# A change to a kernel

A Trainium2 kernel in Tile for eight cores. Each change is traced through the code before it is run; then its result is given, and at the end why.

## The inputs

From the reference program:

~~~python
D_MODEL = 1024
BATCH = 1
SEQ = 2048
DEPTH = 1
S5_WIDTH = D_MODEL
S5_GROUP = 16
S5_GROUPS = S5_WIDTH // S5_GROUP
S5_STATE = 64
SSD_HEAD_DIM = 64
SSD_WIDTH = D_MODEL
SSD_HEADS = SSD_WIDTH // SSD_HEAD_DIM
SSD_GROUPS = 2
SSD_STATE = 128
SSD_CONV = 4
SSD_CHUNK = 128
SSD_CONV_DIM = SSD_WIDTH + 2 * SSD_GROUPS * SSD_STATE
MIX_WIDTH = S5_WIDTH + SSD_WIDTH
IN_PROJ = S5_WIDTH + SSD_WIDTH + SSD_CONV_DIM + SSD_HEADS
IN_SPLITS = (S5_WIDTH, S5_WIDTH + SSD_WIDTH, S5_WIDTH + SSD_WIDTH + SSD_CONV_DIM)
FFN_HIDDEN = ((8 * D_MODEL + 3 * 256 - 1) // (3 * 256)) * 256
EPS = 1e-6
kernel_name = 'hybrid_s5_ssd_parallel_heads'
_first_inputs = setup_float32
_narrow_inputs = setup_float32
~~~

The reference program's inputs, by name, type and shape, before any split over the cores:

~~~text
x: bfloat16 [1, 2048, 1024]
norm_mix: bfloat16 [1, 1024]
w_in: bfloat16 [1, 1024, 3600]
s5_lam_re: bfloat16 [1, 64, 64]
s5_lam_im: bfloat16 [1, 64, 64]
s5_log_step: bfloat16 [1, 64]
s5_b_re: bfloat16 [1, 64, 64, 16]
s5_b_im: bfloat16 [1, 64, 64, 16]
s5_c_re: bfloat16 [1, 64, 16, 64]
s5_c_im: bfloat16 [1, 64, 16, 64]
s5_d: bfloat16 [1, 1024]
s5_w_glu: bfloat16 [1, 1024, 1024]
s5_b_glu: bfloat16 [1, 1024]
s5_norm: bfloat16 [1, 1024]
ssd_conv_w: bfloat16 [1, 4, 1536]
ssd_conv_b: bfloat16 [1, 1536]
ssd_dt_bias: bfloat16 [1, 16]
ssd_a_log: bfloat16 [1, 16]
ssd_d: bfloat16 [1, 16]
ssd_norm: bfloat16 [1, 1024]
w_out: bfloat16 [1, 2048, 1024]
norm_ffn: bfloat16 [1, 1024]
w_gate: bfloat16 [1, 1024, 2816]
w_up: bfloat16 [1, 1024, 2816]
w_down: bfloat16 [1, 2816, 1024]
norm_final: bfloat16 [1024]
~~~

## The kernel

This version passes the check below.

~~~python
import math
import numpy as np
import concourse.bass as bass
from concourse import mybir
from concourse.kernels.custom_comms.mesh import (
    tile_mesh_allgather_device,
    tile_mesh_alltoall_device,
)
ACT = mybir.ActivationFunctionType
ALU = mybir.AluOpType
F32 = mybir.dt.float32
BF = mybir.dt.bfloat16
ALL = ("core_a", "core_b", "hbm")
GROUPS = [list(range(8))]
EPS = 1e-6
TWO_PI = 2.0 * math.pi
C1 = 6.28125
C2 = TWO_PI - C1
MAGIC = 12582912.0
PI_F = 3.1415925
TURN = 6.283185
NB4 = 17
def input_shard_spec():
    g = (None, ALL, None)
    return {
        "s5_lam_re": g,
        "s5_lam_im": g,
        "s5_log_step": (None, ALL),
        "s5_b_re": (None, ALL, None, None),
        "s5_b_im": (None, ALL, None, None),
        "s5_c_re": (None, ALL, None, None),
        "s5_c_im": (None, ALL, None, None),
        "s5_d": (None, ALL),
    }
def kernel(tc, ins, outs):
    nc = tc.nc
    import ml_dtypes
    out = outs[0]
    V, S, G, T = nc.vector, nc.scalar, nc.gpsimd, nc.tensor
    ar = np.arange(128)
    ident_np = np.eye(128, dtype=np.float32)
    u_np = (ar[:, None] <= ar[None, :]).astype(np.float32)
    sl_np = (ar[:, None] > ar[None, :]).astype(np.float32)
    cbf = nc.inline_tensor(
        np.concatenate([ident_np, u_np, sl_np, np.ones((128, 128), np.float32)], axis=1).astype(ml_dtypes.bfloat16),
        name="const_bf",
    )
    kv = np.zeros((128, 17 + 16 + 128 + 66 + 66), np.float32)
    kv[:, 0:17] = np.arange(17)
    kv[:, 17:33] = 15 - np.arange(16)
    kv[:, 33:161] = np.arange(128)
    top = ar < 64
    o = 161
    for a, b, steps in ((0.25, 0.5, kv[0, 0:17]), (0.5, 0.75, kv[0, 0:17]), (0.25, 0.0, kv[0, 17:33]), (0.5, 0.25, kv[0, 17:33])):
        n = len(steps)
        kv[:, o : o + n] = steps
        kv[:, o + 66 : o + 66 + n] = np.where(top, a, b)[:, None]
        o += n
    cf = nc.inline_tensor(np.concatenate([kv, u_np, np.ones((128, 128), np.float32), sl_np], axis=1), name="const_f")
    NKV = kv.shape[1]
    pt = np.zeros((8, 16), np.float32)
    for r in range(8):
        pt[r, 0:8] = np.arange(8) < r
        pt[r, 8] = r > 0
    ptab = nc.inline_tensor(pt, name="pid_tab")
    pools = []
    order = tc.manual_schedule(engines={mybir.EngineType.PE, mybir.EngineType.Activation, mybir.EngineType.DVE, mybir.EngineType.Pool, mybir.EngineType.SP})
    order.__enter__()
    def sb(name, bufs=1):
        p = tc.sbuf_pool(name=name, bufs=bufs)
        pools.append(p)
        return p.__enter__()
    cst = sb("cst")
    wp = sb("wp", 6)
    act = sb("act")
    prm = sb("prm")
    ps = tc.psum_pool(name="ps", bufs=5)
    psp = ps.__enter__()
    pt_ = tc.psum_pool(name="pst", bufs=2)
    ptp = pt_.__enter__()
    pa_ = tc.psum_pool(name="psa", bufs=1)
    pap = pa_.__enter__()
    def mm():
        return psp.tile([128, 512], F32, name="mm")
    def tp():
        return ptp.tile([128, 1024], BF, name="tp")
    def b4(name, shape=(128, 2, 1024), dt=BF):
        return act.tile(list(shape), dt, name=name, tag="b4", bufs=NB4)
    def c2(name, shape=(128, 1024), dt=BF):
        return act.tile(list(shape), dt, name=name, tag="c2", bufs=5)
    def k1(name):
        return act.tile([128, 256], F32, name=name, tag="k1", bufs=5)
    def take(gen, n):
        for _ in range(n):
            if next(gen, gen) is gen:
                return
    def drain(gen):
        for _ in gen:
            pass
    nhalf = cst.tile([128, 4], F32, name="nhalf")
    G.memset(nhalf[:], -0.5)
    ss = act.tile([128, 3], F32, name="ss")
    G.memset(ss[:], 0.0)
    warm = act.tile([128, 1], F32, name="warm")
    V.memset(warm[:], 0.0)
    hp = prm.tile([128, 1], F32, name="hp")
    V.memset(hp[:], math.pi / 2)
    S.activation(warm[:], warm[:], ACT.Exp)
    wz = act.tile([128, 512], BF, name="wz")
    V.memset(wz[:], 0.0)
    pz_ = mm()
    for _ in range(18):
        T.matmul(pz_[:], wz[:, 0:128], wz[:], start=True, stop=True)
    W3 = b4("W3", (128, 8, 256))
    V.memset(W3[:], 0.0)
    pid = nc.sync.partition_id()
    x = ins["x"]
    xr = cst.tile([128, 2, 1024], BF, name="xr")
    for t in range(2):
        nc.sync.dma_start(out=xr[:, t, :], in_=x[0, bass.ds(pid * 256 + t * 128, 128), :])
    xh = c2("xh", (3, 1024))
    nc.sync.dma_start(out=xh[:], in_=x[0, bass.ds((pid * 256 + 2045) % 2048, 3), :])
    ptb = cst.tile([128, 16], F32, name="ptb")
    nc.sync.dma_start(out=ptb[:], in_=ptab[bass.ds(pid, 1), :].to_broadcast([128, 16]))
    cb = cst.tile([128, 512], BF, name="cb")
    nc.scalar.dma_start(out=cb[:], in_=cbf[:, :])
    ident, umask, slow, ones = cb[:, 0:128], cb[:, 128:256], cb[:, 256:384], cb[:, 384:512]
    off = {"norm_mix": 0, "s5_lam_re": 8, "s5_lam_im": 16, "ssd_conv_w": 24, "ssd_conv_b": 72}
    offB = {"s5_norm": 0, "ssd_norm": 8, "norm_ffn": 16, "s5_b_glu": 24}
    vecA = act.tile([84, 128], BF, name="vecA")
    vecB = act.tile([32, 128], BF, name="vecB")
    def rows(ap):
        return ap.rearrange("(r c) -> r c", c=128)
    nc.scalar.dma_start(out=vecA[0:8, :], in_=rows(ins["norm_mix"][0]))
    for nm in ("s5_lam_re", "s5_lam_im"):
        o = off[nm]
        nc.scalar.dma_start(out=vecA[o : o + 8, :].rearrange("r (d n) -> r d n", d=2), in_=ins[nm][0].unsqueeze(1).to_broadcast([8, 2, 64]))
    stb = prm.tile([128, 8], BF, name="stb")
    nc.gpsimd.dma_start(out=stb[:], in_=ins["s5_log_step"][:, :].to_broadcast([128, 8]))
    nc.gpsimd.dma_start(out=vecA[72:84, :], in_=rows(ins["ssd_conv_b"][0]))
    nc.gpsimd.dma_start(out=vecA[24:72, :], in_=rows(ins["ssd_conv_w"][0].rearrange("k c -> (k c)")))
    cfb = cst.tile([128, NKV + 384], F32, name="cfb")
    nc.gpsimd.dma_start(out=cfb[:], in_=cf[:, :])
    uf, onesf, slf = (cfb[:, NKV + 128 * i : NKV + 128 * i + 128] for i in range(3))
    win = ins["w_in"][0].rearrange("(k p) n -> p k n", p=128)
    wdt = cst.tile([128, 8, 16], BF, name="wdt")
    nc.gpsimd.dma_start(out=wdt[:], in_=win[:, :, 3584:3600])
    rowb = cst.tile([1, 1568], BF, name="rowb")
    nc.gpsimd.dma_start(out=rowb[:, 1536:1552], in_=ins["ssd_dt_bias"][:, :])
    hb = cst.tile([128, 32], BF, name="hb")
    nc.gpsimd.dma_start(out=hb[:, 0:16], in_=ins["ssd_a_log"][:, :].to_broadcast([128, 16]))
    def wtile(src, cols):
        t = wp.tile([128, 8, 512], BF, name="w")
        nc.sync.dma_start(out=t[:, :, 0:cols], in_=src)
        return t
    w_u = [wtile(win[:, :, i * 512 : (i + 1) * 512], 512) for i in range(2)]
    Bp = prm.tile([128, 2, 8, 16], BF, name="Bp")
    for i, nm in enumerate(("s5_b_re", "s5_b_im")):
        for d in range(2):
            nc.sync.dma_start(out=Bp[d * 64 : d * 64 + 64, i], in_=ins[nm][0].rearrange("g p h -> p g h"))
    Cn = prm.tile([128, 2, 128], BF, name="Cn")
    for i, nm in enumerate(("s5_c_re", "s5_c_im")):
        nc.sync.dma_start(out=Cn[:, i, :].rearrange("r (d n) -> r d n", d=2), in_=ins[nm][0].rearrange("g h p -> (g h) p").unsqueeze(1).to_broadcast([128, 2, 64]))
    w_x = [None] * 3
    for i in (2, 0):
        w_x[i] = wtile(win[:, :, 2048 + i * 512 : 2048 + (i + 1) * 512], 512)
    dsk = prm.tile([16, 128], BF, name="dsk")
    nc.sync.dma_start(out=dsk[:], in_=ins["s5_d"][:, :].to_broadcast([16, 128]))
    nc.sync.dma_start(out=rowb[:, 0:1536], in_=ins["ssd_conv_b"][:, :])
    nc.sync.dma_start(out=hb[:, 16:32], in_=ins["ssd_d"][:, :].to_broadcast([128, 16]))
    gates = prm.tile([1, 8, 8], BF, name="gates")
    def gate(i, src):
        nc.sync.dma_start(out=gates[:, i, :], in_=src)
    junk = act.tile([128, 1024], BF, name="junk")
    junk2 = c2("junk2")
    S.activation(junk[:], xr[:, 0, :], ACT.Square, accum_out=ss[:, 0:1])
    V.scalar_tensor_tensor(junk2[:], xr[:, 1, :], 1.0, xr[:, 1, :], ALU.mult, ALU.mult, accum_out=ss[:, 1:2])
    rs = act.tile([128, 3], F32, name="rs")
    pv = tp()
    T.transpose(pv[:, 0:84], vecA[:], ident[0:84, 0:84])
    vt = cst.tile([128, 84], F32, name="vt")
    V.tensor_scalar(rs[:, 0:2], ss[:, 0:2], 1.0 / 1024, EPS, ALU.mult, ALU.add)
    G.tensor_tensor(rs[:, 0:2], rs[:, 0:2], nhalf[:, 0:2], ALU.pow)
    V.tensor_copy(out=vt[:], in_=pv[:, 0:84])
    S.activation(junk[0:3, :], xh[:], ACT.Square, accum_out=ss[0:3, 2:3])
    V.tensor_scalar(rs[0:3, 2:3], ss[0:3, 2:3], 1.0 / 1024, EPS, ALU.mult, ALU.add)
    G.tensor_tensor(rs[0:3, 2:3], rs[0:3, 2:3], nhalf[0:3, 0:1], ALU.pow)
    vt2 = cst.tile([128, 32], F32, name="vt2")
    def vcol(nm, i):
        return vt[:, off[nm] + i : off[nm] + i + 1] if nm in off else vt2[:, offB[nm] + i : offB[nm] + i + 1]
    xn = b4("xn")
    xhn = c2("xhn", (3, 1024))
    for t in range(2):
        V.tensor_scalar(xn[:, t, :], xr[:, t, :], rs[:, t : t + 1], None, ALU.mult)
    xnT = b4("xnT", (128, 8, 260))
    N = {}
    step = prm.tile([128, 8], F32, name="step")
    S.activation(step[:], stb[:], ACT.Exp)
    sph = c2("sph")
    cph = c2("cph")
    def s5_params():
        lr = vt[:, 8:16]
        li = vt[:, 16:24]
        e1 = prm.tile([128, 8], F32, name="e1")
        ang = prm.tile([128, 8], F32, name="ang")
        V.tensor_mul(ang[:], li, step[:])
        V.tensor_mul(e1[:], lr, step[:])
        mag = prm.tile([128, 8, 33], F32, name="mag")
        kvec = cfb[:, 0:33].unsqueeze(1).to_broadcast([128, 8, 33])
        V.tensor_tensor(mag[:], e1[:].unsqueeze(2).to_broadcast([128, 8, 33]), kvec, ALU.mult)
        yield
        S.activation(mag[:], mag[:], ACT.Exp)
        sm = prm.tile([128, 8], F32, name="sm")
        th = prm.tile([128, 8], F32, name="th")
        V.tensor_scalar(sm[:], ang[:], 1.0 / TWO_PI, MAGIC, ALU.mult, ALU.add)
        V.tensor_scalar(sm[:], sm[:], MAGIC, None, ALU.subtract)
        V.scalar_tensor_tensor(th[:], sm[:], -C1, ang[:], ALU.mult, ALU.add)
        yield
        V.scalar_tensor_tensor(th[:], sm[:], -C2, th[:], ALU.mult, ALU.add)
        V.tensor_scalar(th[:], th[:], PI_F, -PI_F, ALU.min, ALU.max)
        tht = prm.tile([128, 8], F32, name="tht")
        V.tensor_scalar(tht[:], th[:], 1.0 / TWO_PI, None, ALU.mult)
        args = prm.tile([128, 8, 66], F32, name="args")
        G.tensor_tensor(args[:], tht[:].unsqueeze(2).to_broadcast([128, 8, 66]), cfb[:, 161:227].unsqueeze(1).to_broadcast([128, 8, 66]), ALU.mult)
        G.tensor_tensor(args[:], args[:], cfb[:, 227:293].unsqueeze(1).to_broadcast([128, 8, 66]), ALU.add)
        yield
        t16 = prm.tile([128, 8], F32, name="t16")
        V.tensor_scalar(t16[:], tht[:], 16.0, None, ALU.mult)
        V.tensor_scalar(sm[:], t16[:], MAGIC, MAGIC, ALU.add, ALU.subtract)
        V.tensor_tensor(t16[:], t16[:], sm[:], ALU.subtract)
        phi = b4("phi", (128, 8, 128), F32)
        prn = b4("prn", (128, 1024), F32)
        pf = phi[:].rearrange("p g c -> p (g c)")
        G.tensor_tensor(phi[:], t16[:].unsqueeze(2).to_broadcast([128, 8, 128]), cfb[:, 33:161].unsqueeze(1).to_broadcast([128, 8, 128]), ALU.mult)
        yield
        af = args[:].rearrange("p a b -> p (a b)")
        rnd = b4("rnd", (128, 528), F32)
        V.tensor_scalar(rnd[:], af, MAGIC, MAGIC, ALU.add, ALU.subtract)
        V.tensor_tensor(af, af, rnd[:], ALU.subtract)
        sc = prm.tile([128, 16, 8], F32, name="sc")
        sn, cs, nr, q0 = (sc[:, i, :] for i in range(4))
        S.activation(warm[:], warm[:], ACT.Silu)
        S.activation(sn, th[:], ACT.Sin)
        S.activation(q0, th[:], ACT.Abs)
        S.activation(cs, q0, ACT.Sin, bias=hp[:], scale=-1.0)
        S.activation(af, af, ACT.Sin, scale=TURN)
        lam = vt[:, 8:24].rearrange("p (a g) -> p a g", a=2)
        den2, den, ee, pr, cc = (sc[:, 4:6, :], sc[:, 6, :], sc[:, 7:10, :], sc[:, 10:14, :], sc[:, 14:16, :])
        V.tensor_mul(den2, lam, lam)
        V.tensor_add(den, den2[:, 0], den2[:, 1])
        V.reciprocal(den, den)
        V.tensor_scalar(prn[:], pf, MAGIC, MAGIC, ALU.add, ALU.subtract)
        G.tensor_tensor(pf, pf, prn[:], ALU.subtract)
        yield
        m1 = mag[:, :, 1]
        V.tensor_tensor(nr, cs, m1, ALU.mult)
        V.tensor_tensor(ee[:, 1], sn, m1, ALU.mult)
        V.tensor_scalar(ee[:, 0:3:2], nr.unsqueeze(1).to_broadcast([128, 2, 8]), 1.0, None, ALU.subtract)
        V.tensor_tensor(pr[:, 0:2], ee[:, 0:2], lam, ALU.mult)
        V.tensor_tensor(pr[:, 2:4], ee[:, 1:3], lam, ALU.mult)
        V.tensor_tensor(cc[:, 0], pr[:, 0], pr[:, 1], ALU.add)
        V.tensor_tensor(cc[:, 1], pr[:, 2], pr[:, 3], ALU.subtract)
        V.tensor_tensor(cc, cc, den.unsqueeze(1).to_broadcast([128, 2, 8]), ALU.mult)
        yield
        S.activation(sph[:], pf, ACT.Sin, scale=TURN)
        S.activation(pf, pf, ACT.Abs)
        S.activation(cph[:], pf, ACT.Sin, bias=hp[:], scale=-TURN)
        yield
        PQ1 = args[:, :, 34:66]
        V.tensor_tensor(PQ1.rearrange("p g (a k) -> p g a k", a=2), PQ1.rearrange("p g (a k) -> p g a k", a=2), mag[:, :, 17:33].unsqueeze(2).to_broadcast([128, 8, 2, 16]), ALU.mult)
        H = prm.tile([128, 2, 8, 16], BF, name="H")
        hq = b4("hq", (128, 2, 8, 32), F32)
        for i in range(2):
            V.tensor_tensor(hq[:, i], PQ1, cc[:, i].unsqueeze(2).to_broadcast([128, 8, 32]), ALU.mult)
        V.tensor_tensor(H[:, 0], hq[:, 0, :, 0:16], hq[:, 1, :, 16:32], ALU.add)
        V.tensor_tensor(H[:, 1], hq[:, 0, :, 16:32], hq[:, 1, :, 0:16], ALU.subtract)
        yield
        PQ = prm.tile([128, 8, 34], BF, name="PQ")
        V.tensor_tensor(PQ[:].rearrange("p g (a k) -> p g a k", a=2), args[:, :, 0:34].rearrange("p g (a k) -> p g a k", a=2), mag[:, :, 0:17].unsqueeze(2).to_broadcast([128, 8, 2, 17]), ALU.mult)
        def cmul(dst, Xe, Ye, A, B, n, op, engs):
            t = b4("cm", (128, 8, n, 16))
            sh = [128, 8, n, 16]
            engs[0].tensor_tensor(dst[:], Xe.unsqueeze(3).to_broadcast(sh), A.unsqueeze(2).to_broadcast(sh), ALU.mult)
            engs[1].tensor_tensor(t[:], Ye.unsqueeze(3).to_broadcast(sh), B.unsqueeze(2).to_broadcast(sh), ALU.mult)
            yield
            V.tensor_tensor(dst[:], dst[:], t[:], op)
            yield
        W1t = N["W1t"] = b4("W1t", (128, 8, 16, 16))
        W2a = N["W2a"] = b4("W2a", (128, 8, 17, 16))
        W2b = N["W2b"] = b4("W2b", (128, 8, 16, 16))
        m16 = N["m16"] = b4("m16", (128, 8, 128), F32)
        Pe, Qe = PQ[:, :, 0:17], PQ[:, :, 17:34]
        N["w2a"] = cmul(W2a, Pe, Qe, Cp[:, 0], Cp[:, 1], 17, ALU.add, (G, G))
        N["w2b"] = cmul(W2b, Qe[:, :, 1:17], Pe[:, :, 1:17], Cp[:, 0], Cp[:, 1], 16, ALU.subtract, (G, V))
        yield from cmul(W1t, H[:, 0], H[:, 1], Bp[:, 0], Bp[:, 1], 16, ALU.add, (V, G))
        S.copy(m16[:], mag[:, :, 16:17].to_broadcast([128, 8, 128]))
        V.memset(m16[:, :, 0:1], 0.0)
        yield
    sp = s5_params()
    take(sp, 1)
    V.tensor_scalar(xhn[:], xh[:], rs[0:3, 2:3], ptb[0:3, 8:9], ALU.mult, ALU.mult)
    diag = act.tile([128, 12, 4, 128], BF, name="diag", tag="s16", bufs=2)
    wcv = vt[:, 24:72].rearrange("p (k j) -> p j k", j=12)
    def tap(j):
        G.tensor_tensor(diag[:, j], ident.unsqueeze(1).to_broadcast([128, 4, 128]), wcv[:, j].unsqueeze(2).to_broadcast([128, 4, 128]), ALU.mult)
    uT = b4("uT", (128, 8, 256))
    pu = [mm() for _ in range(4)]
    def u_first(ks):
        for k in ks:
            for j in range(4):
                T.matmul(pu[j][:, 0:256], w_u[0][:, k, j * 128 : (j + 1) * 128], xnT[:, k, 4:260], start=k == 0, stop=k == 7)
    for k2 in range(4):
        p = tp()
        for kk in range(2):
            for t in range(2):
                k = k2 * 2 + kk
                T.transpose(p[:, kk * 512 + t * 128 : kk * 512 + 128 + t * 128], xn[:, t, k * 128 : (k + 1) * 128], ident)
        S.activation(xnT[:, 2 * k2, 4:260], p[:, 0:256], ACT.Copy, scale=vcol("norm_mix", 2 * k2))
        V.tensor_scalar(xnT[:, 2 * k2 + 1, 4:260], p[:, 512:768], vcol("norm_mix", 2 * k2 + 1), None, ALU.mult)
        if k2:
            u_first((2 * k2 - 2, 2 * k2 - 1))
        take(sp, 1)
    u_first((6, 7))
    for j in (8, 9, 10):
        tap(j)
    def uevac(j, p):
        if j % 2:
            V.tensor_copy(out=uT[:, j, :], in_=p[:, 0:256])
        else:
            S.copy(uT[:, j, :], p[:, 0:256])
    for j in range(4):
        uevac(j, pu[j])
    take(sp, 1)
    for j in range(4, 8):
        p = mm()
        for k in range(8):
            T.matmul(p[:, 0:256], w_u[1][:, k, (j - 4) * 128 : (j - 3) * 128], xnT[:, k, 4:260], start=k == 0, stop=k == 7)
        uevac(j, p)
    uAll = b4("uAll", (128, 8, 256))
    tile_mesh_alltoall_device(tc, uAll[:], uT[:], replica_groups=GROUPS, stream="u")
    gate(0, uAll[0:1, 7, 0:8])
    w_x[1] = wtile(win[:, :, 2048 + 512 : 2048 + 1024], 512)
    w_z = [wtile(win[:, :, 1024 + i * 512 : 1024 + (i + 1) * 512], 512) for i in range(2)]
    for nm, o in offB.items():
        nc.sync.dma_start(out=vecB[o : o + 8, :], in_=rows(ins[nm][0]))
    gfin = cst.tile([128, 1024], BF, name="gfin")
    nc.sync.dma_start(out=gfin[:], in_=ins["norm_final"][:].unsqueeze(0).to_broadcast([128, 1024]))
    wglu = ins["s5_w_glu"][0].rearrange("(k p) n -> p k n", p=128)
    wout = ins["w_out"][0].rearrange("(k p) n -> p k n", p=128)
    w_g = [wtile(wglu[:, :, i * 512 : (i + 1) * 512], 512) for i in range(2)]
    w_ob = [wtile(wout[:, 8:16, i * 512 : (i + 1) * 512], 512) for i in range(2)]
    dtp = act.tile([128, 2, 16], F32, name="dtp")
    dta = act.tile([128, 3, 16], F32, name="dta")
    dtb = act.tile([128, 2, 16], BF, name="dtb")
    dhi = act.tile([128, 2, 16], BF, name="dhi")
    edec = act.tile([128, 112], F32, name="edec")
    wx = act.tile([128, 3, 16], BF, name="wx")
    et0 = act.tile([128, 16], BF, name="et0")
    U16 = mybir.dt.uint16
    PAY = 144
    snd = c2("snd", (128, 8, PAY), U16)
    rcv = c2("rcv", (128, 8, PAY), U16)
    seg = [b4("seg", (128, 16, 128)) for _ in range(2)]
    def decays():
        S.activation(dtp[:].rearrange("p a b -> p (a b)"), pd[:, 0:32], ACT.Softplus)
        ahb = act.tile([128, 16], F32, name="ahb")
        S.activation(ahb[:], hb[:, 0:16], ACT.Exp)
        yield
        for t in range(2):
            V.scalar_tensor_tensor(dta[:, t, :], dtp[:, t, :], -1.0, ahb[:], ALU.mult, ALU.mult)
        V.tensor_copy(out=dhi[:], in_=dta[:, 0:2, :])
        V.tensor_copy(out=dta[:, 2, :], in_=dta[:, 0, :])
        V.tensor_copy(out=dtb[:], in_=dtp[:])
        for c in range(2):
            V.tensor_tensor(seg[c][:], umask.unsqueeze(1).to_broadcast([128, 16, 128]), dhi[:, c, :].unsqueeze(2).to_broadcast([128, 16, 128]), ALU.mult)
        yield
        pc = pap.tile([128, 512], F32, name="acc")
        df = dta[:].rearrange("p a b -> p (a b)")
        T.matmul(pc[:, 0:32], uf, df[:, 0:32], start=True, stop=True, skip_group_check=True)
        T.matmul(pc[:, 64:112], slf, df, start=True, stop=False, skip_group_check=True)
        T.matmul(pc[:, 64:80], onesf, df[:, 16:32], start=False, stop=True, skip_group_check=True)
        T.matmul(pc[:, 32:64], onesf, df[:, 0:32], start=True, stop=True, skip_group_check=True)
        S.activation(edec[:], pc[:, 0:112], ACT.Exp)
        V.tensor_mul(edec[:, 48:64], edec[:, 48:64], edec[:, 32:48])
        V.tensor_mul(wx[:, 0:2, :].rearrange("p a b -> p (a b)"), edec[:, 64:96], dtp[:].rearrange("p a b -> p (a b)"))
        V.tensor_mul(wx[:, 2, :], edec[:, 96:112], dtp[:, 0, :])
        V.tensor_copy(out=et0[:], in_=edec[:, 32:48])
        V.tensor_copy(
            out=snd[:, :, 128:PAY].bitcast(F32).rearrange("p (g s) h -> p g s h", g=2),
            in_=edec[:, 48:64].rearrange("p (g h) -> p g h", g=2).unsqueeze(2).to_broadcast([128, 2, 4, 8]),
        )
        yield
    L = [b4("L", (128, 16, 128)) for _ in range(2)]
    def seg_exp():
        for c in range(2):
            for q in range(4):
                p = mm()
                T.matmul(p[:], slow, seg[c][:, q * 4 : q * 4 + 4, :].rearrange("p a b -> p (a b)"), start=True, stop=True)
                S.activation(L[c][:, q * 4 : q * 4 + 4, :].rearrange("p a b -> p (a b)"), p[:], ACT.Exp)
                if q % 2:
                    yield
    p = tp()
    for k in range(8):
        T.transpose(p[:, k * 4 : k * 4 + 3], xhn[:, k * 128 : (k + 1) * 128], ident[0:3, 0:3])
    V.tensor_tensor(xnT[:, :, 1:4], p[:, 0:32].rearrange("p (k c) -> p k c", c=4)[:, :, 0:3], vt[:, 0:8].unsqueeze(2).to_broadcast([128, 8, 3]), ALU.mult)
    take(sp, 2)
    pd = pap.tile([128, 512], F32, name="acc")
    for t in range(2):
        T.matmul(pd[:, t * 16 : t * 16 + 16], ones[0:1, :], rowb[:, 1536:1552], start=t == 0, stop=False, skip_group_check=True)
        for k in range(8):
            T.matmul(pd[:, t * 16 : t * 16 + 16], xnT[:, k, 4 + t * 128 : 132 + t * 128], wdt[:, k, :], start=False, stop=k == 7, skip_group_check=True)
    dc = decays()
    xbc = act.tile([128, 12, 260], BF, name="xbc", tag="b6", bufs=1)
    uc = b4("uc", (128, 8, 16, 16))
    uv = uAll[:].rearrange("p r (c s) -> p s (r c)", s=16)
    U = b4("U", (128, 2, 8, 128))
    def s5_in():
        for q in range(2):
            p = tp()
            for s in range(8):
                T.transpose(p[:, s * 128 : s * 128 + 128], uv[:, q * 8 + s, :], ident)
            V.tensor_copy(out=uc[:, :, q * 8 : q * 8 + 8, :].rearrange("p g s h -> p s g h"), in_=p[:].rearrange("p (s g h) -> p s g h", s=8, g=8))
            yield
        for hf in range(2):
            p = tp()
            for g in range(8):
                T.transpose(p[:, g * 128 : g * 128 + 128], uc[:, g, hf * 8 : hf * 8 + 8, :].rearrange("p s h -> p (s h)"), ident)
            S.copy(U[:, hf].rearrange("p g c -> p (g c)"), p[:])
            yield
    Cp = prm.tile([128, 2, 8, 16], BF, name="Cp")
    W1a = b4("W1a", (128, 2, 8, 128))
    W1b = b4("W1b", (128, 2, 8, 128))
    def w1_t():
        W1t = N["W1t"]
        for hf in range(2):
            p = tp()
            for g in range(8):
                T.transpose(p[:, g * 128 : g * 128 + 128], W1t[:, g, hf * 8 : hf * 8 + 8, :].rearrange("p s h -> p (s h)"), ident)
            pv2 = p[:].rearrange("p (g r) -> p g r", r=128)
            S.copy(W1a[:, hf], pv2)
            V.tensor_copy(out=W1b[:, hf, :, 0:64], in_=pv2[:, :, 64:128])
            S.mul(W1b[:, hf, :, 64:128], pv2[:, :, 0:64], -1.0)
            yield
    wt = w1_t()
    si = s5_in()
    sx = seg_exp()
    for n, j in enumerate((8, 9, 10, 11, 0, 1, 2, 3, 4, 5, 6, 7)):
        p = mm()
        for k in range(8):
            T.matmul(p[:, 0:259], w_x[j // 4][:, k, (j % 4) * 128 : (j % 4 + 1) * 128], xnT[:, k, 1:260], start=k == 0, stop=k == 7)
        if n == 0:
            p2 = tp()
            for i in range(2):
                T.transpose(p2[:, i * 128 : i * 128 + 128], Cn[:, i, :], ident)
            V.tensor_copy(out=Cp[:].rearrange("p a g h -> p (a g h)"), in_=p2[:, 0:256])
        (V.tensor_copy if n < 4 else S.copy)(out=xbc[:, j, 0:259], in_=p[:, 0:259])
        if n == 0:
            take(sp, 1)
            for t in (11, 0, 1, 2, 3, 4, 5, 6, 7):
                tap(t)
        if n in (0, 8):
            take(dc, 1)
        if n in (3, 4, 6, 7):
            take(si, 1)
        if n == 5:
            drain(sp)
            take(dc, 1)
        if n in (7, 8):
            take(wt, 1)
        if n > 8:
            take(sx, 1)
    drain(sx)
    W1t, W2a, W2b, m16 = (N[i] for i in ("W1t", "W2a", "W2b", "m16"))
    BC = c2("BC", (128, 4, 256))
    def conv_bc():
        for j in range(4):
            p = mm()
            for k in range(4):
                T.matmul(p[:, 0:256], diag[:, 8 + j, k, :], xbc[:, 8 + j, k : k + 256], start=k == 0, stop=k == 3)
            S.activation(BC[:, j, :], p[:, 0:256], ACT.Silu, bias=vcol("ssd_conv_b", 8 + j))
            yield
    wst = b4("wst", (128, 1024), F32)
    tmp = b4("tmp", (128, 1024), F32)
    pcs = b4("pcs", (128, 2, 8, 128))
    G.memset(pcs[:, :, :, 0:1], 0.0)
    def s5_states(q):
        cols = slice(q * 512, q * 512 + 512)
        pa, pb = mm(), mm()
        for w, pp in ((W1a, pa), (W1b, pb)):
            for g4 in range(4):
                g = q * 4 + g4
                for hf in range(2):
                    T.matmul(pp[:, g4 * 128 : g4 * 128 + 128], w[:, hf, g, :], U[:, hf, g, :], start=hf == 0, stop=hf == 1, skip_group_check=True)
        V.tensor_tensor(wst[:, cols], pa[:], cph[:, cols], ALU.mult)
        V.tensor_tensor(tmp[:, cols], pb[:], sph[:, cols], ALU.mult)
        V.tensor_tensor(wst[:, cols], wst[:, cols], tmp[:, cols], ALU.add)
        V.tensor_tensor_scan(wst[:, cols], m16[:].rearrange("p g c -> p (g c)")[:, cols], wst[:, cols], 0.0, ALU.mult, ALU.add)
    def s5_rotate(q):
        cols = slice(q * 512, q * 512 + 512)
        w3 = wst[:, cols].rearrange("p (g c) -> p g c", c=128)
        for i, tb in enumerate((cph, sph)):
            V.tensor_tensor(pcs[:, i, q * 4 : q * 4 + 4, 1:128], w3[:, :, 0:127], tb[:, cols].rearrange("p (g c) -> p g c", c=128)[:, :, 0:127], ALU.mult)
    def hsplit(ap):
        return ap.rearrange("q (h p) -> q p h", p=64)
    def hv(ap):
        return ap.rearrange("q (g p h) -> q g p h", g=2, h=8)
    def hbc(ap):
        return ap.rearrange("q (g h) -> q g h", g=2).unsqueeze(2).to_broadcast([128, 2, 64, 8])
    def ph(ap):
        return ap.rearrange("q (p h) -> q p h", h=8)
    xs = b4("xs")
    def conv_x():
        for c in range(2):
            for h in range(2):
                p = mm()
                T.matmul(p[:], ones[0:1, :], rowb[:, h * 512 : h * 512 + 512], start=True, stop=False, skip_group_check=True)
                for i in range(4):
                    for k in range(4):
                        T.matmul(
                            p[:, i * 128 : (i + 1) * 128],
                            xbc[:, h * 4 + i, c * 128 + k : c * 128 + k + 128],
                            diag[:, h * 4 + i, k, :],
                            start=False,
                            stop=(i == 3 and k == 3),
                            skip_group_check=True,
                        )
                S.activation(ph(xs[:, c, h * 512 : h * 512 + 512]), hsplit(p[:]), ACT.Silu)
                yield
    dskd = prm.tile([16, 8, 16], F32, name="dskd")
    V.tensor_tensor(dskd[:], dsk[:].rearrange("p (g h) -> p g h", h=16), ident[0:16, 0:16].unsqueeze(1).to_broadcast([16, 8, 16]), ALU.mult)
    Kt = b4("Kt", (16, 8, 256))
    zs = b4("zs")
    def zproj():
        for t in range(2):
            for h in range(2):
                p = mm()
                for k in range(8):
                    T.matmul(p[:], xnT[:, k, 4 + t * 128 : 132 + t * 128], w_z[h][:, k, :], start=k == 0, stop=k == 7)
                S.activation(zs[:, t, h * 512 : h * 512 + 512], p[:], ACT.Silu)
                yield
    zp = zproj()
    CBm = act.tile([128, 4, 128], BF, name="CBm")
    t1 = b4("t1")
    def cb_masked():
        for c in range(2):
            p = mm()
            for g in range(2):
                T.matmul(p[:, g * 128 : g * 128 + 128], BC[:, g, c * 128 : c * 128 + 128], BC[:, 2 + g, c * 128 : c * 128 + 128], start=True, stop=True, skip_group_check=True)
            V.tensor_tensor(CBm[:, c * 2 : c * 2 + 2, :], p[:, 0:256].rearrange("p (g l) -> p g l", g=2), umask.unsqueeze(1).to_broadcast([128, 2, 128]), ALU.mult)
        for c in range(2):
            for q in range(4):
                lq = L[c][:, q * 4 : q * 4 + 4, :]
                V.tensor_tensor(lq, lq, CBm[:, c * 2 + q // 2, :].unsqueeze(1).to_broadcast([128, 4, 128]), ALU.mult)
    def ssd_in():
        for c in range(2):
            for g in range(2):
                p = mm()
                for h in range(8):
                    T.matmul(p[:, h * 64 : h * 64 + 64], L[c][:, g * 8 + h, :], ph(xdt[:, c, g * 512 : g * 512 + 512])[:, :, h], start=True, stop=True, skip_group_check=True)
                V.tensor_tensor(hsplit(t1[:, c, g * 512 : g * 512 + 512]), hsplit(p[:]), ph(xsD[:, c, g * 512 : g * 512 + 512]), ALU.add)
            yield
    cx, cbc, w2a, w2b, zp, sd = conv_x(), conv_bc(), N["w2a"], N["w2b"], zproj(), ssd_in()
    take(w2a, 1)
    take(w2b, 1)
    drain(cbc)
    drain(w2a)
    for gp in range(4):
        p = mm()
        for g2 in range(2):
            g = gp * 2 + g2
            T.matmul(p[0:16, g2 * 256 : g2 * 256 + 256], W1t[:, g, 15, :], W2a[:, g, 0:16, :].rearrange("p t h -> p (t h)"), start=True, stop=True, skip_group_check=True)
        pk = p[0:16, :].rearrange("p (g k) -> p g k", k=256)
        gs2 = slice(gp * 2, gp * 2 + 2)
        V.tensor_tensor(Kt[:, gs2, 0:16], pk[:, :, 0:16], dskd[:, gs2, :], ALU.add)
        S.copy(out=Kt[:, gs2, 16:256], in_=pk[:, :, 16:256])
    for s in range(8):
        nc.sync.dma_start(out=W3[s * 16 : s * 16 + 16, :, s * 16 : 256], in_=Kt[:, :, 0 : 256 - 16 * s])
    s5_states(0)
    take(cx, 2)
    s5_states(1)
    take(cx, 2)
    Brm = act.tile([128, 2, 256], BF, name="Brm")
    p = tp()
    for c in range(2):
        for g in range(2):
            T.transpose(p[:, (c * 2 + g) * 128 : (c * 2 + g + 1) * 128], BC[:, g, c * 128 : c * 128 + 128], ident)
    S.copy(Brm[:].rearrange("p a b -> p (a b)"), p[:, 0:512])
    xw = act.tile([128, 3, 1024], BF, name="xw", tag="b6", bufs=1)
    for i, c in enumerate((0, 1)):
        V.tensor_tensor(hv(xw[:, i, :]), hv(xs[:, c, :]), hbc(wx[:, i, :]), ALU.mult)
    xsD = b4("xsD")
    for c in range(2):
        G.tensor_tensor(hv(xsD[:, c, :]), hv(xs[:, c, :]), hbc(hb[:, 16:32]), ALU.mult)
    for g in range(2):
        p = mm()
        for c in range(2):
            T.matmul(p[:], Brm[:, c, g * 128 : g * 128 + 128], xw[:, c, g * 512 : g * 512 + 512], start=c == 0, stop=c == 1)
        S.copy(snd[:, g * 4 : g * 4 + 4, 0:128].bitcast(BF), p[:].rearrange("p (s f) -> p s f", s=4))
    tile_mesh_alltoall_device(tc, rcv[:], snd[:], replica_groups=GROUPS, stream="s")
    G.tensor_tensor(hv(xw[:, 2, :]), hv(xs[:, 0, :]), hbc(wx[:, 2, :]), ALU.mult)
    take(zp, 2)
    drain(w2b)
    for q in range(2):
        s5_rotate(q)
    pvo = b4("pvo", (128, 8, 128))
    G.memset(pvo[:, 0, :], 0.0)
    G.tensor_copy(out=pvo[:, 1, :], in_=rcv[:, 0, 0:128].bitcast(BF))
    ef = b4("ef", (128, 7, 128), F32)
    for r in range(1, 7):
        e_in = ef[:, r - 1, :] if r > 1 else rcv[:, 0, 0:128].bitcast(BF)
        e_out = ef[:, r, :]
        G.tensor_tensor(e_out.rearrange("q (p h) -> q p h", h=8), e_in.rearrange("q (p h) -> q p h", h=8), rcv[:, r, 128:PAY].bitcast(F32).unsqueeze(1).to_broadcast([128, 16, 8]), ALU.mult)
        G.tensor_tensor(e_out, e_out, rcv[:, r, 0:128].bitcast(BF), ALU.add)
    G.tensor_copy(out=pvo[:, 2:8, :], in_=ef[:, 1:7, :])
    prev = b4("prev")
    tile_mesh_alltoall_device(tc, prev[:, 0, :].rearrange("p (s f) -> p s f", s=8), pvo[:], replica_groups=GROUPS, stream="s")
    gate(1, prev[0:1, 0, 0:8])
    w_oa = [wtile(wout[:, 0:8, i * 512 : (i + 1) * 512], 512) for i in range(2)]
    gs = b4("gs", (128, 16, 8, 16))
    gT = b4("gT", (128, 128, 16))
    gA = b4("gA", (128, 8, 256))
    for gp in range(4):
        p = mm()
        for g2 in range(2):
            g = gp * 2 + g2
            o = p[:, g2 * 256 : g2 * 256 + 256]
            T.matmul(o, pcs[:, 0, g, :], W2a[:, g, 1:17, :].rearrange("p t h -> p (t h)"), start=True, stop=False, skip_group_check=True)
            T.matmul(o, pcs[:, 1, g, :], W2b[:, g].rearrange("p t h -> p (t h)"), start=False, stop=False, skip_group_check=True)
            T.matmul(o, U[:, 0, g, :], W3[:, g, :], start=False, stop=False, skip_group_check=True)
            T.matmul(o[:, 128:256], U[:, 1, g, :], W3[:, g, 0:128], start=False, stop=True, skip_group_check=True)
        S.activation(
            gs[:, :, gp * 2 : gp * 2 + 2, :].rearrange("p t g h -> p g t h"),
            p[:].rearrange("p (g t h) -> p g t h", g=2, t=16),
            ACT.Gelu_apprx_tanh,
        )
    cb_masked()
    xdt = b4("xdt")
    for c in range(2):
        V.tensor_tensor(hv(xdt[:, c, :]), hv(xs[:, c, :]), hbc(dtb[:, c, :]), ALU.mult)
    for q in range(2):
        p = tp()
        for t in range(8):
            T.transpose(p[:, t * 128 : t * 128 + 128], gs[:, q * 8 + t].rearrange("p g h -> p (g h)"), ident)
        S.copy(out=gT[:, :, q * 8 : q * 8 + 8].rearrange("p c t -> p t c"), in_=p[:].rearrange("p (t c) -> p t c", t=8))
    tile_mesh_alltoall_device(tc, gA[:], gT[:].rearrange("p (s c) t -> p s (c t)", s=8), replica_groups=GROUPS, stream="g")
    drain(zp)
    pv = tp()
    T.transpose(pv[:, 0:32], vecB[:], ident[0:32, 0:32])
    V.tensor_copy(out=vt2[:], in_=pv[:, 0:32])
    hbg = act.tile([128, 8], F32, name="hbg")
    V.tensor_scalar(hbg[:], vt2[:, 24:32], 0.5, None, ALU.mult)
    S0 = c2("S0")
    for g in range(2):
        p = mm()
        T.matmul(p[:], Brm[:, 0, g * 128 : g * 128 + 128], xw[:, 2, g * 512 : g * 512 + 512], start=True, stop=True)
        S.copy(S0[:, g * 512 : g * 512 + 512], p[:])
    drain(sd)
    yb = b4("yb")
    sy = act.tile([128, 2], F32, name="sy")
    def yoff(c):
        for g in range(2):
            cs_ = slice(g * 512, g * 512 + 512)
            p = mm()
            T.matmul(p[:], BC[:, 2 + g, c * 128 : c * 128 + 128], prev[:, c, cs_], start=True, stop=True)
            ev = edec[:, c * 16 + g * 8 : c * 16 + g * 8 + 8].unsqueeze(1).to_broadcast([128, 64, 8])
            V.tensor_tensor(hsplit(yb[:, c, cs_]), ph(p[:]), ev, ALU.mult)
        V.tensor_tensor(yb[:, c, :], yb[:, c, :], t1[:, c, :], ALU.add)
        (V if c else G).tensor_tensor(yb[:, c, :], yb[:, c, :], zs[:, c, :], ALU.mult)
    V.tensor_tensor(hv(prev[:, 1, :]), hv(prev[:, 0, :]), hbc(et0[:]), ALU.mult)
    V.tensor_tensor(prev[:, 1, :], prev[:, 1, :], S0[:], ALU.add)
    yoff(0)
    yoff(1)
    ya = b4("ya", (128, 8, 256))
    sg = b4("sg", (128, 8, 256))
    sq = b4("sq", (128, 8, 256))
    def glu(n):
        p = mm()
        for k in range(8):
            T.matmul(p[:, 0:256], w_g[n // 4][:, k, (n % 4) * 128 : (n % 4 + 1) * 128], gA[:, k, :], start=k == 0, stop=k == 7)
        S.activation(sg[:, n, :], p[:, 0:256], ACT.Tanh, bias=hbg[:, n : n + 1], scale=0.5)
        yield
        V.scalar_tensor_tensor(sg[:, n, :], sg[:, n, :], 1.0, gA[:, n, :], ALU.add, ALU.mult)
        V.tensor_scalar(ya[:, n, :], sg[:, n, :], vcol("s5_norm", n), None, ALU.mult)
        G.tensor_tensor(sq[:, n, :], sg[:, n, :], sg[:, n, :], ALU.mult)
        yield
    gl = [glu(n) for n in range(8)]
    for n in range(4):
        take(gl[n], 1)
    for c in range(2):
        S.activation(junk[:], yb[:, c, :], ACT.Square, accum_out=sy[:, c : c + 1])
    for n in range(4, 8):
        take(gl[n], 1)
    take(gl[0], 1)
    take(gl[1], 1)
    V.tensor_scalar(sy[:], sy[:], 1.0 / 1024, EPS, ALU.mult, ALU.add)
    G.tensor_tensor(sy[:], sy[:], nhalf[:, 0:2], ALU.pow)
    take(gl[2], 1)
    take(gl[3], 1)
    for c in range(2):
        V.tensor_scalar(yb[:, c, :], yb[:, c, :], sy[:, c : c + 1], None, ALU.mult)
    ybT = b4("ybT", (128, 8, 256))
    for k2 in range(4):
        p = tp()
        for kk in range(2):
            k = k2 * 2 + kk
            for c in range(2):
                T.transpose(p[:, kk * 256 + c * 128 : kk * 256 + c * 128 + 128], yb[:, c, k * 128 : k * 128 + 128], ident)
        S.activation(ybT[:, 2 * k2, :], p[:, 0:256], ACT.Copy, scale=vcol("ssd_norm", 2 * k2))
        V.tensor_scalar(ybT[:, 2 * k2 + 1, :], p[:, 256:512], vcol("ssd_norm", 2 * k2 + 1), None, ALU.mult)
    for n in range(4, 8):
        take(gl[n], 1)
    eps = act.tile([128, 2], F32, name="eps")
    V.memset(eps[:, 0:1], EPS)
    V.memset(eps[:, 1:2], 4.0 * EPS)
    def rstd_of(src, dst, e):
        pz = pap.tile([128, 512], F32, name="acc")
        for k in range(8):
            if k == 7:
                yield
            T.matmul(pz[:, 0:256], ones, src[:, k, :], start=k == 0, stop=k == 7)
        S.activation(dst, pz[:, 0:256], ACT.Abs_reciprocal_sqrt, bias=eps[:, e : e + 1], scale=1.0 / 1024)
    xa = b4("xa", (128, 8, 256))
    def out_ssd(n):
        wc = slice((n % 4) * 128, (n % 4 + 1) * 128)
        p = mm()
        for t in range(2):
            T.matmul(p[:, t * 128 : t * 128 + 128], xr[:, t, n * 128 : n * 128 + 128], ident, start=t == 0, stop=False, skip_group_check=True)
        for k in range(8):
            T.matmul(p[:, 0:256], w_ob[n // 4][:, k, wc], ybT[:, k, :], start=False, stop=k == 7, skip_group_check=True)
        if n % 2:
            S.copy(xa[:, n, :], p[:, 0:256])
        else:
            V.tensor_copy(out=xa[:, n, :], in_=p[:, 0:256])
    for n in range(8):
        out_ssd(n)
        if n == 5:
            S.activation(warm[:], warm[:], ACT.Abs_reciprocal_sqrt, bias=eps[:, 0:1])
    ra = k1("ra")
    drain(rstd_of(sq, ra[:], 1))
    x1 = b4("x1", (128, 8, 256))
    sq2 = b4("sq2", (128, 8, 256))
    hU = b4("hU", (128, 8, 256))
    hT = b4("hT", (128, 8, 256))
    for n in range(8):
        wc = slice((n % 4) * 128, (n % 4 + 1) * 128)
        p = mm()
        for k in range(8):
            T.matmul(p[:, 0:256], w_oa[n // 4][:, k, wc], ya[:, k, :], start=k == 0, stop=k == 7)
        t_ = k1("xt")
        V.tensor_tensor(t_[:], p[:, 0:256], ra[:], ALU.mult)
        V.tensor_tensor(x1[:, n, :], t_[:], xa[:, n, :], ALU.add)
        V.tensor_scalar(hU[:, n, :], x1[:, n, :], vcol("norm_ffn", n), None, ALU.mult)
        S.activation(sq2[:, n, :], x1[:, n, :], ACT.Square)
    rf = k1("rf")
    rn = rstd_of(sq2, rf[:], 0)
    take(rn, 1)
    RAW = 3
    wgate = ins["w_gate"][0].rearrange("(k p) n -> p k n", p=128)
    wup = ins["w_up"][0].rearrange("(k p) n -> p k n", p=128)
    wdown = ins["w_down"][0].rearrange("(k p) n -> p k n", p=128)
    ff = act.tile([128, 22, 256], BF, name="ff", tag="s16", bufs=2)
    wd = []
    def load_down():
        a = len(wd)
        if a < 11:
            t = b4("wd")
            nc.sync.dma_start(out=t[:], in_=wdown[:, a * 2 : a * 2 + 2, :])
            wd.append(t)
    for b in range(6):
        n4 = 4 if b < 5 else 2
        wg = wtile(wgate[:, :, b * 512 : b * 512 + n4 * 128], n4 * 128)
        wu = wtile(wup[:, :, b * 512 : b * 512 + n4 * 128], n4 * 128)
        if b >= 2:
            load_down()
            load_down()
            load_down()
        for i in range(n4):
            j = b * 4 + i
            h_ = hU if j < RAW else hT
            p, p2 = mm(), mm()
            for k in range(8):
                T.matmul(p[:, 0:256], wg[:, k, i * 128 : i * 128 + 128], h_[:, k, :], start=k == 0, stop=k == 7)
            if j == 0:
                drain(rn)
            for k in range(8):
                T.matmul(p2[:, 0:256], wu[:, k, i * 128 : i * 128 + 128], h_[:, k, :], start=k == 0, stop=k == 7)
            gt = act.tile([128, 256], BF, name="gt", bufs=3)
            if j < RAW:
                gf = k1("gf")
                V.tensor_tensor(gf[:], p[:, 0:256], rf[:], ALU.mult)
                S.activation(gt[:], gf[:], ACT.Silu)
                gu = k1("gu")
                V.tensor_tensor(gu[:], p2[:, 0:256], rf[:], ALU.mult)
                V.tensor_tensor(ff[:, j, :], gu[:], gt[:], ALU.mult)
                if j < 2:
                    for n in range(4 * j, 4 * j + 4):
                        V.tensor_tensor(hT[:, n, :], hU[:, n, :], rf[:], ALU.mult)
            else:
                S.activation(gt[:], p[:, 0:256], ACT.Silu)
                V.tensor_tensor(ff[:, j, :], p2[:, 0:256], gt[:], ALU.mult)
    fin = b4("fin")
    S.activation(warm[:], warm[:], ACT.Abs_reciprocal_sqrt, bias=eps[:, 0:1])
    sf = act.tile([128, 2], F32, name="sf")
    sfh = act.tile([128, 2, 2], F32, name="sfh")
    for t in range(2):
        pp = [mm(), mm()]
        for h in range(2):
            for i in range(4):
                T.matmul(pp[h][:, i * 128 : i * 128 + 128], x1[:, h * 4 + i, t * 128 : t * 128 + 128], ident, start=i == 0, stop=False, skip_group_check=True)
            for j in range(22):
                T.matmul(pp[h][:], ff[:, j, t * 128 : t * 128 + 128], wd[j // 2][:, j % 2, h * 512 : h * 512 + 512], start=False, stop=j == 21, skip_group_check=True)
            S.activation(junk[:, 0:512], pp[h][:], ACT.Square, accum_out=sfh[:, t, h : h + 1])
            if h == 0:
                V.tensor_scalar(sfh[:, t, 0:1], sfh[:, t, 0:1], 1.0 / 1024, EPS, ALU.mult, ALU.add)
        S.activation(sf[:, t : t + 1], sfh[:, t, 1:2], ACT.Abs_reciprocal_sqrt, bias=sfh[:, t, 0:1], scale=1.0 / 1024)
        for h in range(2):
            hs = slice(h * 512, h * 512 + 512)
            V.scalar_tensor_tensor(fin[:, t, hs], pp[h][:], sf[:, t : t + 1], gfin[:, hs], ALU.mult, ALU.mult)
        ev_ = act.tile([128, 8, 1024], BF, name="every", tag="s16", bufs=2)
        tile_mesh_allgather_device(tc, ev_[:], fin[:, t, :], "R P F -> S P R F", replica_groups=GROUPS)
        nc.sync.dma_start(out=out[0].rearrange("(r t p) d -> t p r d", r=8, t=2)[t], in_=ev_[:])
    order.__exit__(None, None, None)
    pa_.__exit__(None, None, None)
    pt_.__exit__(None, None, None)
    ps.__exit__(None, None, None)
    for p in reversed(pools):
        p.__exit__(None, None, None)
~~~

## The check

Each version is built for the chip and then run in the instruction-level simulator with its race detector on. The run must end, and the outputs must be finite and agree with the reference within bounds. A version can fail by a data race, a semaphore race, a deadlock, NaN or inf, wrong values, a read of memory that it has not written, or a refusal by the build. The simulator fills memory that was never written with NaN and refuses most reads of bytes that still belong to an earlier tile. Tile gives a tile its slot at its first write; tiles of one tag take their slots in the order in which the code first writes them, while other ready work may be reordered; a deadlock over slots is found when the kernel is built.

## Change 1, to the kernel above

~~~diff
--- before.py
+++ after.py
@@ -2,6 +2,8 @@
 import numpy as np
 import concourse.bass as bass
 from concourse import mybir
+from concourse.libnrt import PhysicalAddress, get_dma_mask_from_physical, logical_to_physical_core_id
+from concourse.kernels.custom_comms.operand import DstId, remote_transfer
 from concourse.kernels.custom_comms.mesh import (
     tile_mesh_allgather_device,
     tile_mesh_alltoall_device,
@@ -799,6 +801,32 @@
                 S.activation(gt[:], p[:, 0:256], ACT.Silu)
                 V.tensor_tensor(ff[:, j, :], p2[:, 0:256], gt[:], ALU.mult)
     fin = b4("fin")
+    ev = [[wp.tile([128, 4, 1024], BF, name="w") for _ in range(2)] for _ in range(2)]
+    def collect(t, src, ev):
+        with tc.collective(replica_groups=GROUPS, shared_outs=[e[:] for e in ev], sems=1, stream=("out", t)) as cc:
+            (recv,) = cc.sems
+            for arm in tc.SwitchCoreId([mybir.EngineType.Pool], n=256):
+                first = arm.logical - arm.logical % 8
+                phys = [logical_to_physical_core_id(first + r, arm.node_id_4, trn_type="TRN2") for r in range(8)]
+                masks = [get_dma_mask_from_physical(p, phys[0]) for p in phys]
+                me = arm.logical % 8
+                to = PhysicalAddress.from_phys(phys[0])
+                cc.remote_dma_fused(
+                    [
+                        remote_transfer(
+                            dst_ids=[DstId(rid=to.rid, pnc=to.pnc)],
+                            dma_engine_mask=masks[me],
+                            remote_sem=recv.sem,
+                            src=src,
+                            dst=ev[me // 4][:, me % 4, :],
+                        )
+                    ]
+                )
+                if me == 0:
+                    cc.wait_inc(recv, sum(bin(m).count("1") for m in masks), acquire=[e[:] for e in ev])
+        o = out[0].rearrange("(r t p) d -> t p r d", r=8, t=2)[t]
+        for q in range(2):
+            nc.sync.dma_start(out=o[:, q * 4 : q * 4 + 4, :], in_=ev[q][:])
     S.activation(warm[:], warm[:], ACT.Abs_reciprocal_sqrt, bias=eps[:, 0:1])
     sf = act.tile([128, 2], F32, name="sf")
     sfh = act.tile([128, 2, 2], F32, name="sfh")
@@ -816,9 +844,7 @@
         for h in range(2):
             hs = slice(h * 512, h * 512 + 512)
             V.scalar_tensor_tensor(fin[:, t, hs], pp[h][:], sf[:, t : t + 1], gfin[:, hs], ALU.mult, ALU.mult)
-        ev_ = act.tile([128, 8, 1024], BF, name="every", tag="s16", bufs=2)
-        tile_mesh_allgather_device(tc, ev_[:], fin[:, t, :], "R P F -> S P R F", replica_groups=GROUPS)
-        nc.sync.dma_start(out=out[0].rearrange("(r t p) d -> t p r d", r=8, t=2)[t], in_=ev_[:])
+        collect(t, fin[:, t, :], ev[t])
     order.__exit__(None, None, None)
     pa_.__exit__(None, None, None)
     pt_.__exit__(None, None, None)
~~~

### Trace

1. The diff, in order.
 - The imports add `PhysicalAddress`, `get_dma_mask_from_physical`, `logical_to_physical_core_id`, `DstId` and `remote_transfer`.
 - `ev` adds four tiles `[128, 4, 1024]` BF of pool `wp`, name "w" (6 slots), indexed `ev[t][q]`.
 - `collect(t, src, ev)` adds a collective with one semaphore, stream `("out", t)`, a per-core switch on Pool, one remote transfer per core, a wait in the `me == 0` arm only, and two SP stores of `ev[q]` into `out`.
 - In the final loop, `ev_` (tag "s16"), `tile_mesh_allgather_device` and the single store go; `collect(t, fin[:, t, :], ev[t])` comes in.

2. Size and tag. A "w" tile is `[128, 8, 512]` BF: 8 * 512 * 2 = 8192 bytes per partition. An `ev` tile is 4 * 1024 * 2 = 8192 bytes. Equal, so `wp` does not grow. Tag "s16" still holds `diag` and `ff`, 12 * 4 * 128 * 2 = 12288 and 22 * 256 * 2 = 11264 bytes. Its maximum was `ev_` at 8 * 1024 * 2 = 16384, so that tag shrinks. Space closes.

3. Slots. Does taking four "w" slots deadlock? The last six weight tiles are `wg`, `wu` of b = 3, 4, 5. First writes run in code order: `ev[0][0]`, `ev[0][1]` take the slots of b = 3, and `ev[1][0]`, `ev[1][1]` those of b = 4. Those weights are last read by gate/up matmuls for j = 12..15 and j = 16..19. Both precede the down projection on PE, which precedes `fin` and hence either transfer. No released reader depends on an `ev` tile. The slot order has no cycle.

4. Shapes and indices. `src` is `fin[:, t, :]`, `[128, 1024]`. `dst=ev[me // 4][:, me % 4, :]` is also `[128, 1024]`. For me = 0 it is `ev[0][:, 0, :]`, for me = 3 `ev[0][:, 3, :]`, for me = 4 `ev[1][:, 0, :]`, and for me = 7 `ev[1][:, 3, :]`. The eight destinations are disjoint. The stores take `o[:, 0:4, :]` and `o[:, 4:8, :]`, where `o` is p r d, so rank r lands in block r. The old store had the same layout for r = 0..7. Indices close, and both sides are SBUF or DRAM, legal for DMA.

5. Semaphore count. Core me sends with `dma_engine_mask=masks[me]`, and core 0 waits for the sum of the set bits over all eight masks. The Trainium skill's DMA page says that each participating engine's last descriptor adds one after that engine's data. If the remote form does the same, all eight transfers are needed to reach the sum. A partial set of senders cannot reach it, since the total is the full sum. The internals of `remote_transfer` are left out. The two calls use separate `cc.sems` and streams 0 and 1, so t = 1 increments cannot meet the t = 0 wait on the printed lines.

6. Remote overwrite. Could core 7 write core 0's `ev[0][1]` while core 0 still reads b = 3 weights there? `shared_outs=[e[:] for e in ev]` declares these tiles to the collective, whose ready signalling lies in the unseen `tc.collective`. No fault is shown by the printed lines. The source `fin[:, t, :]` is written by both `V.scalar_tensor_tensor` calls before the call to `collect`, and the t = 1 writes go to other columns.

7. Destination cores. Who receives? `to = PhysicalAddress.from_phys(phys[0])` is the same in every arm of one group of eight, and `dst_ids` has that one entry. With eight cores logical 0..7, `first` = 0.
 - me = 0: sends block 0 to itself, then waits for all eight.
 - me = 3: sends block 3 to core 0, with no wait.
 - me = 7: sends block 7 to core 0, with no wait.
 So core 0's four `ev` tiles are completely filled, and on cores 1..7 not one byte of `ev` is written by anyone. The replaced allgather, with pattern "R P F -> S P R F", filled `ev_` on every core.

8. Are the stores confined to core 0? The loop `for q in range(2): nc.sync.dma_start(out=o[:, q * 4 : q * 4 + 4, :], in_=ev[q][:])` stands outside the `for arm in tc.SwitchCoreId(...)` loop and outside `if me == 0`. It is emitted on SP for all eight cores. On core 3 at t = 0 it reads all 2 * 8192 bytes per partition of `ev[0][0]` and `ev[0][1]`.

9. What do those bytes hold on core 3? By step 3 the slot last carried a `wg` or `wu` tile of b = 3. At build time the declaration in `shared_outs` gives the new tile its slot, and the build sees a writer, the collective; so the build has no evident reason to refuse the store. At run time no transfer targets core 3 and no local instruction writes `ev`. The bytes still belong to the weight tile. The check refuses most reads of bytes that still belong to an earlier tile.

10. Could the run pass because only core 0's `out` is compared? Then core 0 is right: its wait with `acquire=[e[:] for e in ev]` precedes the two stores. But all eight cores run, and the refusal concerns the read on cores 1..7, not the comparison. Whether declaring `shared_outs` makes the simulator regard the tile as written on a core that receives nothing is left out. If it did, cores 1..7 would store finite weight values in `out`, and a comparison of every core's output would fail by wrong values.

11. Could a hang come first? Cores 1..7 have no wait on `recv`, and core 0's count is met by eight sends, each gated only by its own `fin` and the collective's signalling. t = 1 on core 0's Pool follows the t = 0 wait, and the peers' t = 0 sends do not need core 0's t = 1. No cycle is shown. Pool's earlier work ends with the `sq` multiplies, so no instruction is trapped behind the switch.

12. Removed block. The allgather's waits go together with `ev_`; nothing else read `ev_`. The `fin` tile has no later writer, so losing its release costs nothing.

13. Weighing. Slots, shapes, counts and the core 0 path close. The remaining fault is certain on every schedule: cores 1..7 read `ev[0][0]` and its siblings through an unconditional SP store, although every transfer names core 0 alone. The first such read is the t = 0, q = 0 store, on bytes that last held a b = 3 weight tile. Forecast: a refused read of another tile's data. Wrong values on the other cores come second if the read is let through; a pass is left only if those cores' reads and outputs are both disregarded.

Verdict before the run: it reads memory that it has not written, or goes out of bounds (chance of passing: 30 in 100).

### Result

The version read memory that it had not written, or went out of bounds.

~~~text
concourse.bass_interp.WorkerFailure: Worker process crashed during simulation: 4 (exit code 1), 5 (exit code 1), 7 (exit code 1)
Worker 4 raised RuntimeError: Attempt to read data for sbuf tensor w_2091 (id: 194) accessed memory that's potentially conflicting with
- w_1852 (line 155, id: 169)
(The other workers' errors are in this exception's `raised`, and on stderr.)
~~~

## Trying a fix

Steps 8 and 9 found it: on worker 4 the unconditional SP store reads w_2091, an `ev` tile that no transfer fills there, while its bytes still belong to w_1852, likely a gate or up weight tile. The stores must run on the collecting core alone.

~~~diff
--- before.py
+++ after.py
@@ -826,6 +826,8 @@
                     cc.wait_inc(recv, sum(bin(m).count("1") for m in masks), acquire=[e[:] for e in ev])
         o = out[0].rearrange("(r t p) d -> t p r d", r=8, t=2)[t]
-        for q in range(2):
-            nc.sync.dma_start(out=o[:, q * 4 : q * 4 + 4, :], in_=ev[q][:])
+        for arm in tc.SwitchCoreId([mybir.EngineType.SP], n=256):
+            if arm.logical % 8 == 0:
+                for q in range(2):
+                    nc.sync.dma_start(out=o[:, q * 4 : q * 4 + 4, :], in_=ev[q][:])
     S.activation(warm[:], warm[:], ACT.Abs_reciprocal_sqrt, bias=eps[:, 0:1])
     sf = act.tile([128, 2], F32, name="sf")
~~~

The stores now run only on the core that receives all eight blocks, after its announced count, so cores 1..7 read no `ev` byte. Sizes, slots and semaphore counts stay. Two risks remain: a second switch, on SP and with arms that hold nothing, may be refused by the build, and `out` on cores 1..7 stays unwritten, which fails if every core's output is compared. The second risk weighs most. Chance of passing: 62 in 100.

The patched version passed the check.

The run shows that keeping the stores to the collecting core removes the refused read, and that the switch on SP with empty arms builds; the patched version was not run on a chip. The patch cures the fault and keeps the gather to one core. Cores 1..7 no longer write `out` themselves, and the pass does not show whether `out` is shared or only partly compared. Sending to all eight cores would also fill every `ev`, but would give up that gather.

## Why change 1 failed

The deciding rule, that most reads of bytes still owned by an earlier tile are refused, comes from the check and the message. The count announced in the `me == 0` arm is no protection: after the join the other arms are padded up to it, so the peers' stores are released although no data came. Before the change, the allgather filled `ev_` on every core.

On a chip cores 1 to 7 would store stale weights into `out` (not run). Whether that spoils the result depends on whether `out` is shared, which is not printed.

The trace in hindsight. The forecast was right, by the right cause. Steps 7 to 9 decided it.

Step 11 is false in "t = 1 on core 0's Pool follows the t = 0 wait": `cc.wait_inc` without `block_collective=True` only declares the count and holds no engine; this core's later accesses of the `acquire` buffers wait. Step 7's "then waits for all eight" has the same fault. Step 11 is also false in "Cores 1..7 have no wait on `recv`": their stores stand after the join and wait for the largest count over the arms, which the join fills up for them.

Step 12 is false in "The `fin` tile has no later writer": the t = 1 `V.scalar_tensor_tensor` calls write `fin[:, 1, hs]` later, in other columns, as step 6 says.

The failing result settles the doubt left open in step 10: declaring `shared_outs` does not make the tile count as written on a core that receives nothing. Steps 5 and 6 leaned on the unseen internals of `remote_transfer` and `tc.collective`; the patched version kept those lines and passed.

To carry over. When a gather to all cores becomes a gather to one core, check that every later read of the receive buffer sits inside an arm of that core, in a switch that covers the reading engine, or that the other cores have filled the bytes they read in some other way; a count announced in one arm does not supply data to the others.
